# Transformer layer with two gated attention branches and a squared-ReLU feed-forward

A Trainium2 kernel in raw Bass, and a series of changes to it. Each change is traced through the code, then its result is given.

One core runs the whole layer as five hand-written engine programs: SP moves weights, constants and most of the spills, PE does the matmuls and transposes, and ACT, Pool and DVE do the elementwise work. Weights and activations are split into a high and a low part, and `three` adds three matmuls per product to keep precision. The PSUM banks have named roles: `GEMM` for projections, `SC` for scores, `TR` for transposes, `PV` for attention sums, and `RING`, which takes over the `SC` and `PV` banks, for the output projection and the second feed-forward product. Numbered lists (`TILES`, `BATCHES`, `SCORES`) give each work item an index. Counting semaphores such as `gemm_done`, `tr_done`, `tr_hi` and `tr_lo` order the engines by those indices, and `ln_done` counts normalised tiles.

## The inputs

The reference program's inputs, by name, type and shape:

~~~text
x: float32 [1, 1024, 1024]
ln_in_g: float32 [1024]
ln_in_b: float32 [1024]
rel_bias: float32 [32, 24]
w_in: float32 [1, 1024, 6400]
lambda_q1: float32 [1, 64]
lambda_k1: float32 [1, 64]
lambda_q2: float32 [1, 64]
lambda_k2: float32 [1, 64]
subln_g: float32 [1, 128]
sinks: float32 [1, 16]
w_branch_a: float32 [1, 1024, 1024]
w_branch_b: float32 [1, 1024, 1024]
w_out: float32 [1, 1024, 1024]
ln1_g: float32 [1, 1024]
ln1_b: float32 [1, 1024]
w_ff1: float32 [1, 1024, 4096]
w_ff2: float32 [1, 4096, 1024]
ln2_g: float32 [1, 1024]
ln2_b: float32 [1, 1024]
~~~

## The kernel

This version passes the check below. Parts that the changes do not touch are left out, as marked.

~~~python
import math
from contextlib import ExitStack
import numpy as np
import concourse.bass as bass
from concourse import mybir
F32 = mybir.dt.float32
F32R = mybir.dt.float32r
ALU = mybir.AluOpType
ACT = mybir.ActivationFunctionType
P = 128
SEQ = 1024
DM = 1024
KT = DM // P
NT = SEQ // P
HALF = 512
CHUNK = 64
HD = 64
A_HEADS = 8
B_HEADS = 16
B_PAIRS = B_HEADS // 2
BUCKETS = 32
D_FF = 4 * DM
FF_STEPS = D_FF // (2 * P)
ALPHA = 2.0 ** 0.25
EPS = 1e-5
MASKED = -1e30
LAMBDA_INIT = 0.2
SCALE = HD ** -0.5
LINE = 384
NEAR = 255
Q_A, K_A, V_A, Q_B, K_B, V_B, G_A, G_B = 0, 1024, 2048, 3072, 4096, 4224, 4352, 5376
TILES = ([(k, h) for h in range(A_HEADS) for k in ("qa", "ka", "va")]
# ... lines 33 to 35 left out
TILE = {t: n for n, t in enumerate(TILES)}
FREED_BY_ACT = ("va", "vb", "ga", "gb")
def freed(kind_by_act, group):
    return sum((TILES[g // 2][0] in FREED_BY_ACT) == kind_by_act for g in range(group + 1))
def count_of(kinds, group):
    return sum(TILES[g // 2][0] in kinds for g in range(group + 1))
BATCHES = []
# ... lines 43 to 51 left out
            BATCHES += [("pa", _h, _i - 1, b) for b in range(1 + (_i - 1) // 4)]
BATCHES += [("pa", A_HEADS - 1, NT - 1, b) for b in range(2)]
BATCHES += [("vb", 0, b) for b in range(2)]
BATCHES += [("pb", j, s, b) for j in range(B_PAIRS) for s in range(NT // 2) for b in range(2)]
BATCHES += [(kind, t, b) for kind in ("yb", "ya", "h1") for t in range(NT) for b in range(2)]
BATCH = {b: n for n, b in enumerate(BATCHES)}
SCORES = [("a", h, i, m, c) for h in range(A_HEADS) for i in range(NT) for c in range(1 + i // 4) for m in range(2)]
SCORES += [("b", j, s, m, 0) for j in range(B_PAIRS) for s in range(NT // 2) for m in range(2)]
SCORE = {s: n for n, s in enumerate(SCORES)}
HALVES = [1, 1, 1, 1, 2, 2, 2, 2]
def program(nc, x, ln_in_g, ln_in_b, rel_bias, w_in, lambda_q1, lambda_k1, lambda_q2, lambda_k2, subln_g, sinks,
            w_branch_a, w_branch_b, w_out, ln1_g, ln1_b, w_ff1, w_ff2, ln2_g, ln2_b, bucket_onehot, identity, out):
    h_spill = nc.dram_tensor("h_spill", (SEQ, DM), F32, kind="Internal").ap()
    o_spill = nc.dram_tensor("o_spill", (SEQ, DM), F32, kind="Internal").ap()
    mix_spill = nc.dram_tensor("mix_spill", (KT, P, SEQ), F32, kind="Internal").ap()
    bias_line = nc.dram_tensor("bias_line", (A_HEADS + B_HEADS, LINE), F32, kind="Internal").ap()
    bias_rows = nc.dram_tensor("bias_rows", (A_HEADS + B_HEADS, P, LINE), F32, kind="Internal").ap()
    with ExitStack() as ctx:
        def sb(name, shape, dt=F32):
            return ctx.enter_context(nc.sbuf_tensor(name, shape, dt))
        def sem(name):
            return ctx.enter_context(nc.semaphore(name))
# ... lines 74 to 121 left out
        neg_mean = small[:, 68:70]
        sink4 = small[:, 160:192].rearrange("p (j b m) -> p j b m", b=2, m=2)
        mx4, neg_max4, sums4, inv4, esink4 = (small[:, 192 + 8 * n:200 + 8 * n].rearrange("p (s c) -> p s c", s=2) for n in range(5))
        sq_sum = small[:, 72:136].rearrange("p (t h) -> p t h", h=A_HEADS)
        std = small[:, 136:138]
        banks = [ctx.enter_context(nc.psum_tensor(f"bank{i}", [P, HALF], F32)) for i in range(8)]
        GEMM, SC, TR, PV = banks[0:2], banks[2:5], banks[5:7], banks[7]
        RING = [banks[2], banks[3], banks[4], banks[7]]
        ln_in_loaded = sem("ln_in_loaded")
        table_loaded = sem("table_loaded")
        const_loaded = sem("const_loaded")
        x_loaded = [sem(f"x_loaded{t}") for t in range(NT)]
        raw_loaded = sem("raw_loaded")
        w_hi_done = sem("w_hi_done")
        w_lo_done = sem("w_lo_done")
        gemm_done = sem("gemm_done")
        freed_act = sem("freed_act")
        freed_dve = sem("freed_dve")
        qk_hi = sem("qk_hi")
# ... lines 141 to 189 left out
        lam_act = sem("lam_act")
        lam_dve = sem("lam_dve")
        eps_ready = sem("eps_ready")
        dve_chain = sem("dve_chain")
        act_chain = sem("act_chain")
        pool_chain = sem("pool_chain")
        stored = sem("stored")
        y_norm = sem("y_norm")
        sq_done = sem("sq_done")
        block = ctx.enter_context(nc.Block())
        def w_source(kind, n):
            cols = {"qa": Q_A, "ka": K_A, "va": V_A, "kb": K_B, "vb": V_B, "ga": G_A, "gb": G_B}
            if kind == "qb":
                src = w_in[0].rearrange("(t p) c -> p t c", p=P)
                return [(w_raw[:, :, g * HD:(g + 1) * HD],
                         src[:, :, Q_B + (n + 8 * g) * HD:Q_B + (n + 8 * g + 1) * HD]) for g in range(2)]
            if kind == "mb":
                return [(w_raw[g * HD:(g + 1) * HD, :, :],
                         w_branch_b[0, g * HALF:(g + 1) * HALF, n * P:(n + 1) * P].rearrange("(t p) c -> p t c", p=HD))
                        for g in range(2)]
            if kind in cols:
                src = w_in[0, :, cols[kind] + n * P:cols[kind] + (n + 1) * P]
            elif kind == "ma":
                src = w_branch_a[0, :, n * P:(n + 1) * P]
            else:
                src = w_ff1[0, :, n * P:(n + 1) * P]
            src = src.rearrange("(t p) c -> p t c", p=P)
            return [(w_raw[:, g * 4:g * 4 + 4, :], src[:, g * 4:g * 4 + 4, :]) for g in range(2)]
        def row(a):
            a = a if len(a.shape) == 1 else a[0]
            return a.partition_broadcast(P)
# ... lines 221 to 252 left out
            dst = hT if kind in ("h0", "h1") else y
            return [(dst[part][:, 4 * b:4 * b + 4, t * P:(t + 1) * P], bank[:, :, :])]
        @block.sync
        def _(sp):
            def load_weights(n):
                if n >= 1:
                    sp.wait_ge(w_lo_done, n)
                for dst, src in w_source(*TILES[n]):
                    sp.dma_start(dst, src).then_inc(raw_loaded, 16)
            def constants(signal, *pairs):
                for dst, src in pairs:
                    sp.dma_start(dst, src).then_inc(signal, 16)
            for t in range(NT):
                sp.dma_start(res[:, t, :], x[0, t * P:(t + 1) * P, :]).then_inc(x_loaded[t], 16)
                if t == 0:
                    sp.dma_start(ln_in[0], row(ln_in_g)).then_inc(ln_in_loaded, 16)
                    sp.dma_start(ln_in[1], row(ln_in_b)).then_inc(ln_in_loaded, 16)
                if t == 1:
                    constants(table_loaded, (ident[:, :], identity), (onehot, bucket_onehot), (table, rel_bias))
                if t == 2:
                    load_weights(0)
            constants(const_loaded, (sink, row(sinks)), (sub_g, subln_g.rearrange("o e -> e o")),
                      *[(lam_rows[:, n, :], row(a)) for n, a in enumerate((lambda_q1, lambda_k1, lambda_q2, lambda_k2))])
            load_weights(1)
            sp.wait_ge(line_sb_done, 1)
            sp.dma_start(bias_line, line_sb).then_inc(line_dram, 16)
            sp.wait_ge(line_dram, 16)
            for g in range(3):
                sp.dma_start(bias_rows[8 * g:8 * g + 8],
                             bass.AP(bias_line.tensor, 8 * g * LINE, [[LINE, 8], [0, P], [1, LINE]])).then_inc(rows_dram[g], 16)
            def skewed(head, first, n):
                return bass.AP(bias_rows.tensor, head * P * LINE + NEAR + first, [[LINE - 1, P], [1, n]])
            def load_bias_a(h):
                if h >= 2:
                    sp.wait_ge(scores_read, SCORE[("a", h - 1, 0, 0, 0)])
                sp.dma_start(bias_a[:, h % 2, SEQ - 2 * P:SEQ], skewed(h, -P, 2 * P)).then_inc(bias_loaded[h % 2], 16)
            def load_bias_b(j):
                if j >= 2:
                    sp.wait_ge(scores_read, SCORE[("b", j - 1, 0, 0, 0)])
                for m in range(2):
                    sp.dma_start(bias_b[:, j % 2, m, :], skewed(A_HEADS + j + 8 * m, -CHUNK, 192)).then_inc(bias_b_loaded[j % 2], 16)
            sp.wait_ge(rows_dram[0], 16)
            load_bias_a(0)
            for t in range(NT):
                sp.wait_ge(ln_done, t + 1)
                sp.dma_start(h_spill[t * P:(t + 1) * P, :], res[:, t, :]).then_inc(spilled, 16)
            for n in range(2, len(TILES)):
                kind, i = TILES[n]
# ... lines 301 to 311 left out
                if n >= 3 and TILES[n - 3][0] == "mb":
                    c = TILES[n - 3][1]
                    sp.wait_ge(freed_dve, freed(False, 2 * (n - 3) + 1))
                    sp.dma_start(mix_spill[c], mix[:, c % 4, :]).then_inc(mix_stored[c % 4], 16)
                    if c == 0:
                        for slot in range(4):
                            sp.wait_ge(o_stored[slot], 16 * A_HEADS * NT // 4)
                    sp.dma_start(res[:, c, :], o_spill[c * P:(c + 1) * P, :]).then_inc(o_loaded[c], 16)
                if kind == "ga" and i >= 4:
                    sp.wait_ge(mix_stored[i - 4], 32)
# ... lines 322 to 345 left out
                if kind == "ff" and i == 2:
                    sp.wait_ge(ln_done, 2 * NT)
                    sp.dma_start(ln_late[0], row(ln2_g)).then_inc(late_loaded, 16)
                    sp.dma_start(ln_late[1], row(ln2_b)).then_inc(late_loaded, 16)
            for t in range(NT):
                sp.wait_ge(ln_done, 2 * NT + t + 1)
                sp.dma_start(out[0, t * P:(t + 1) * P, :], res[:, t, :]).then_inc(stored, 16)
            sp.wait_ge(stored, 16 * NT)
            sp.wait_ge(spilled, 16 * NT)
# ... lines 355 to 358 left out
        def _(pe):
            def three(bank, lhs, rhs, start, stop):
                pe.matmul(bank, lhs[0], rhs[0], start=start, stop=False)
                pe.matmul(bank, lhs[0], rhs[1], start=False, stop=False)
                return pe.matmul(bank, lhs[1], rhs[0], start=False, stop=stop)
            def group(n, half, kts=range(KT)):
                g = 2 * n + half
                if kts[0] == 0:
                    pe.wait_ge(w_lo_done, n + 1)
                    if g >= 2:
                        act = TILES[(g - 2) // 2][0] in FREED_BY_ACT
                        pe.wait_ge(freed_act if act else freed_dve, freed(act, g - 2))
                right = y if TILES[n][0] in ("ma", "mb") else hT
                for t in kts:
                    mm = three(GEMM[g % 2][:, :], [a[:, n % 2, t, :] for a in w],
                               [a[:, t, half * HALF:(half + 1) * HALF] for a in right], t == 0, t == KT - 1)
                if kts[-1] == KT - 1:
                    mm.then_inc(gemm_done, 1)
            def transposes(batch):
                n = BATCH[batch]
                if n >= 2:
                    pe.wait_ge(tr_lo, n - 1)
                for at, src in probs_tiles(batch):
                    mm = pe.transpose(TR[n % 2][:, at * P:(at + 1) * P], src, ident[:, :])
                mm.then_inc(tr_done, 1)
            def scores(kind, h, i, c, pieces):
                units = [SCORE[(kind, h, i, m, c)] for m in range(2)]
                if units[1] >= 3:
                    pe.wait_ge(scores_read, units[1] - 2)
                for queries, keys, at in pieces:
                    for left, right in ((0, 0), (0, 1), (1, 0)):
                        for m in range(2):
                            rows = slice(m * HD, (m + 1) * HD)
                            mm = pe.matmul(SC[units[m] % 3][:, at:at + keys.stop - keys.start], q[left][rows, h % 2, queries],
                                           k[right][rows, h % 2 if kind == "a" else 0, keys], start=not (left or right), stop=left == 1)
                            if left == 1 and at == pieces[-1][2]:
                                mm.then_inc(scores_done, 1)
            pe.wait_ge(table_loaded, 3 * 16)
            pe.matmul(GEMM[0][0:A_HEADS + B_HEADS, 0:LINE], table, onehot, start=True, stop=True).then_inc(line_done, 1)
            for t in range(NT):
                pe.wait_ge(ln_done, t + 1)
                for b in range(2):
                    transposes(("h0", t, b))
                if t == 4:
                    pe.wait_ge(line_sb_done, 1)
                    pe.wait_ge(tr_lo, 8)
                    group(0, 0)
# ... lines 406 to 411 left out
            def attend_a(h, i):
                n = h * NT + i
                pe.wait_ge(tr_lo, BATCH[("pa", h, i, i // 4)] + 1)
                if n:
                    pe.wait_ge(pv_read, n)
                for t in range(i + 1):
                    pe.matmul(PV[:, 0:2 * P], pT[0][:, t, :], v_a[:, t, :, :], start=t == 0, stop=False)
                    mm = pe.matmul(PV[:, 0:P], pT[1][:, t, :], v_a[:, t, 0, :], start=False, stop=t == i)
                mm.then_inc(pv_done, 1)
            for h in range(A_HEADS):
                at = 0
                for i in range(NT):
                    if i == 0:
                        pe.wait_ge(freed_dve, freed(False, 2 * TILE[("ka", h)] + 1))
                    for c in range(1 + i // 4):
                        scores("a", h, i, c, [(slice(i * P, (i + 1) * P), slice(c * HALF, min((c + 1) * HALF, (i + 1) * P)), 0)])
                    prev = (h, i - 1) if i else (h - 1, NT - 1)
                    if prev[0] >= 0:
                        pe.wait_ge(probs_ready, prev[0] * NT + prev[1] + 1)
                        for b in range(1 + prev[1] // 4):
                            transposes(("pa",) + prev + (b,))
                    for _ in range(HALVES[i]):
                        n = 3 * (h + 1) + at // 4
                        group(n, at // 2 % 2, range(at % 2 * 4, at % 2 * 4 + 4))
                        at += 1
                    if prev[0] >= 0:
                        attend_a(*prev)
                    if i == 0:
                        pe.wait_ge(freed_act, freed(True, 2 * TILE[("va", h)] + 1))
                        for b in range(2):
                            transposes(("va", h, b))
# ... lines 443 to 499 left out
            for t in range(NT + 1):
                if t < NT:
                    for half in range(2):
                        if ring >= 4:
                            pe.wait_ge(ring_read, ring - 3)
                        for n in range(KT):
                            if ring == 0:
                                pe.wait_ge(wo_lo[n % 2], n // 2 + 1)
                            mm = three(RING[ring % 4][:, :], [a[:, n, t * P:(t + 1) * P] for a in hT],
                                       [a[:, n, half * HALF:(half + 1) * HALF] for a in y], n == 0, n == KT - 1)
                        mm.then_inc(ring_done, 1)
                        ring += 1
                if t >= 1:
                    pe.wait_ge(ln_done, NT + t)
                    for b in range(2):
                        transposes(("h1", t - 1, b))
            for s in range(FF_STEPS + 1):
                if s < FF_STEPS:
                    for n in range(2):
                        for half in range(2):
                            if s == 0 and n == 0:
                                pe.wait_ge(tr_lo, BATCH[("h1", 4 * half + 3, 1)] + 1)
                            group(TILE[("ff", 2 * s + n)], half)
                if s >= 1:
                    o = (s - 1) % 2
                    pe.wait_ge(u_lo, 4 * s)
                    pe.wait_ge(w2_lo, s)
                    for t in range(NT):
                        for half in range(2):
                            pe.wait_ge(ring_read, ring - 3)
                            for n in range(2):
                                mm = three(RING[ring % 4][:, :], [a[:, o, n, t * P:(t + 1) * P] for a in u],
# ... lines 532 to 535 left out
        def _(act):
            ticks = [0]
            splits = [0]
            def link(ins):
                ticks[0] += 1
                ins.then_inc(act_chain, 1)
                act.wait_ge(act_chain, ticks[0])
            def split_weights(upto):
                while splits[0] <= min(upto, len(TILES) - 1):
                    n = splits[0]
                    act.wait_ge(raw_loaded, 32 * (n + 1))
                    if n >= 2:
                        act.wait_ge(gemm_done, 2 * (n - 1))
                    act.activation(w[0][:, n % 2], w_raw[:, :, :], ACT.Copy).then_inc(w_hi_done, 1)
                    splits[0] += 1
            def batch_hi(batch, scale=1.0):
                act.wait_ge(tr_done, BATCH[batch] + 1)
                for dst, src in batch_views(batch, 0):
                    ins = act.activation(dst, src, ACT.Copy, scale=scale)
                ins.then_inc(tr_hi, 1)
            def group_hi(n, half):
# ... lines 557 to 561 left out
                if kind in ("qa", "qb"):
                    act.activation(q[0][:, h % 2, cols], src, ACT.Copy, scale=SCALE).then_inc(qk_hi, 1)
                elif kind in ("ka", "kb"):
                    act.activation(k[0][:, h % 2, cols], src, ACT.Copy).then_inc(qk_hi, 1)
                elif kind in ("va", "vb"):
                    act.activation(vT[:, cols], src, ACT.Copy).then_inc(freed_act, 1)
                else:
                    act.activation(res[:, h, cols], src, ACT.Sigmoid).then_inc(freed_act, 1)
            def root(n, t):
                act.wait_ge(var_ready, n + 1)
                act.activation(std[:, n % 2:n % 2 + 1], mean_var[:, 2 * (n % 2) + 1:2 * (n % 2) + 2], ACT.Sqrt, bias=eps).then_inc(std_done, 1)
                act.activation(res[:, t, :], res[:, t, :], ACT.Identity, bias=neg_mean[:, n % 2:n % 2 + 1]).then_inc(ln_centred, 1)
            act.wait_ge(eps_ready, 1)
            for t in range(NT):
                root(t, t)
                if t == 0:
                    act.wait_ge(line_done, 1)
                    act.activation(line_sb, GEMM[0][0:A_HEADS + B_HEADS, 0:LINE], ACT.Copy).then_inc(line_sb_done, 1)
                if t in (1, 2):
                    split_weights(t - 1)
                if t >= 2:
                    for b in range(2):
                        batch_hi(("h0", t - 2, b))
            for t in (NT - 2, NT - 1):
                for b in range(2):
                    batch_hi(("h0", t, b))
            act.wait_ge(lam_dve, 1)
            act.activation(lam_e[:, 2:4], lam_e[:, 0:2], ACT.Exp).then_inc(lam_act, 1)
            for n in range(3):
# ... lines 591 to 594 left out
            def store_rows(n):
                h, i = n // NT, n % NT
                act.wait_ge(o_scaled, n + 1)
                act.dma_start(o_spill[i * P:(i + 1) * P, h * P:(h + 1) * P], o_rows[:, n % 4, :]).then_inc(o_stored[n % 4], 16)
            def out_rows(n, h, i):
                act.wait_ge(pv_read, n + 1)
                act.wait_ge(inv_ready, n + 1)
                if n >= 4:
                    act.wait_ge(o_stored[n % 4], 16 * (n // 4))
                act.activation(o_rows[:, n % 4, :], o_sum[:, n % 2, 0:P], ACT.Copy, scale=inv[:, i % 2, 0:1]).then_inc(o_scaled, 1)
                if n >= 1:
                    act.wait_ge(sq_done, n)
                act.activation(unused[:, :], o_sum[:, n % 2, 0:P], ACT.Square, scale=inv[:, i % 2, 0:1],
                               accum_out=sq_sum[:, i, h:h + 1]).then_inc(sq_done, 1)
                if n >= 1:
                    store_rows(n - 1)
            def prev_a(h, i, steps=NT):
                return (h, i - 1) if i else (h - 1, steps - 1)
# ... lines 613 to 662 left out
            for b in range(2):
                batch_hi(("pb", B_PAIRS - 1, NT // 2 - 1, b))
            act.wait_ge(sq_done, A_HEADS * NT)
            act.activation(sq_sum[:, :, :], sq_sum[:, :, :], ACT.Sqrt, bias=eps, scale=1.0 / P).then_inc(y_norm, 1)
            for kind in ("b", "a"):
                for c in range(KT):
# ... lines 669 to 674 left out
                for c in range(KT):
                    split_weights(TILE[("m" + kind, c)] + 1)
                    if kind == "a":
                        for half in range(2):
                            act.wait_ge(mixed, 2 * c + half + 1)
                            cols = slice(half * HALF, (half + 1) * HALF)
                            act.activation(hT[0][:, c, cols], res[:, c, cols], ACT.Copy).then_inc(merged_hi, 1)
            act.wait_ge(gemm_done, 2 * TILE[("ma", KT - 1)] + 2)
            for n in range(KT):
                act.wait_ge(wo_loaded[n], 16)
                act.activation(y[0][:, n, :], mix[:, n % 4, :], ACT.Copy).then_inc(wo_hi, 1)
            for t in range(NT):
                root(NT + t, t)
# ... lines 688 to 697 left out
                    act.wait_ge(ring_done, 2 * NT + (s - 1) * 2 * NT)
                act.activation(w2[0][:, s % 2], w2_raw, ACT.Copy).then_inc(w2_hi, 1)
                for n in range(2):
                    split_weights(TILE[("ff", 2 * s + n)] + 1)
                    for half in range(2):
                        act.wait_ge(u_full_done, 4 * s + 2 * n + half + 1)
                        cols = slice(half * HALF, (half + 1) * HALF)
                        act.activation(u[0][:, s % 2, n, cols], u_full[:, n, cols], ACT.Copy).then_inc(u_hi, 1)
            for t in range(NT):
                root(2 * NT + t, t)
        @block.gpsimd
        def _(pool):
            ticks = [0]
            splits = [0]
            def link(ins):
                ticks[0] += 1
                ins.then_inc(pool_chain, 1)
                pool.wait_ge(pool_chain, ticks[0])
            def split_weights(upto):
                while splits[0] <= min(upto, len(TILES) - 1):
                    n = splits[0]
                    pool.wait_ge(w_hi_done, n + 1)
                    pool.tensor_tensor(w[1][:, n % 2], w_raw[:, :, :], w[0][:, n % 2].bitcast(F32), ALU.subtract).then_inc(w_lo_done, 1)
                    splits[0] += 1
            def gain(n, g, t):
                pool.wait_ge(ln_centred, n + 1)
                pool.tensor_tensor(res[:, t, :], res[:, t, :], g, ALU.mult).then_inc(ln_gain, 1)
            def bias_a_rest(h):
                slot = h % 2
                pool.wait_ge(bias_loaded[slot], 16 * (h // 2 + 1))
                pool.tensor_copy(bias_a[:, slot, 0:SEQ - 2 * P], bias_a[:, slot, SEQ - 2 * P:SEQ - 2 * P + 1].broadcast_to([P, SEQ - 2 * P])).then_inc(bias_ready, 1)
            pool.memset(eps, EPS).then_inc(eps_ready, 1)
            pool.wait_ge(ln_in_loaded, 32)
            for t in range(NT):
                gain(t, ln_in[0], t)
                if t in (1, 2):
                    split_weights(t - 1)
            bias_a_rest(0)
            for n in range(2, TILE[("gb", 1)] + 1):
                split_weights(n)
                kind, i = TILES[n]
                if kind == "qa" and i >= 1:
                    bias_a_rest(i)
                if kind == "vb":
                    pass
                j = n - TILE[("qb", 0)] - 2
                if n == TILE[("qb", 1)]:
                    pool.wait_ge(probs_ready, A_HEADS * NT)
                    pool.wait_ge(tr_done, BATCH[("pa", A_HEADS - 1, NT - 1, 1)] + 1)
                    pool.memset(s_b[:, :, :, :, 0:CHUNK], 0.0).then_inc(sb_zero, 1)
                if j >= 0:
                    for s in range(NT // 2):
                        o = j * NT // 2 + s
                        pool.wait_ge(pv_read, A_HEADS * NT + o + 1)
                        pool.wait_ge(inv_ready, A_HEADS * NT + o + 1)
                        pool.tensor_tensor(res[:, 2 * s:2 * s + 2, j * P:(j + 1) * P].rearrange("p b (m e) -> p b m e", m=2),
                                           o_sum[:, o % 2, :].rearrange("p (b m e) -> p b m e", b=2, m=2),
                                           inv4[:, o % 2, :].rearrange("p (b m) -> p b m", b=2).unsqueeze(3).broadcast_to([P, 2, 2, HD]),
                                           ALU.mult).then_inc(o_scaled, 1)
            for n in range(TILE[("gb", 2)], TILE[("ff", 0)] + 1):
                split_weights(n)
            for n in range(0, KT, 2):
                pool.wait_ge(wo_hi, n + 1)
                pool.tensor_tensor(y[1][:, n, :], mix[:, n % 4, :], y[0][:, n, :].bitcast(F32), ALU.subtract).then_inc(wo_lo[0], 1)
            pool.wait_ge(late_loaded, 32)
            for t in range(NT):
                gain(NT + t, ln_late[0], t)
            for s in range(FF_STEPS):
                pool.wait_ge(w2_hi, s + 1)
                pool.tensor_tensor(w2[1][:, s % 2], w2_raw, w2[0][:, s % 2].bitcast(F32), ALU.subtract).then_inc(w2_lo, 1)
                for n in range(2):
                    split_weights(TILE[("ff", 2 * s + n)] + 1)
                    for half in range(2):
                        pool.wait_ge(u_hi, 4 * s + 2 * n + half + 1)
                        cols = slice(half * HALF, (half + 1) * HALF)
                        pool.tensor_tensor(u[1][:, s % 2, n, cols], u_full[:, n, cols], u[0][:, s % 2, n, cols].bitcast(F32),
                                           ALU.subtract).then_inc(u_lo, 1)
            pool.wait_ge(late_loaded, 64)
            for t in range(NT):
                gain(2 * NT + t, ln_late[0], t)
        @block.vector
        def _(dve):
            ticks = [0]
            def link(ins):
                ticks[0] += 1
                ins.then_inc(dve_chain, 1)
                dve.wait_ge(dve_chain, ticks[0])
            def batch_lo(batch, scale=None):
                dve.wait_ge(tr_hi, BATCH[batch] + 1)
                for (dst, src), (hi, _) in zip(batch_views(batch, 1), batch_views(batch, 0)):
                    if scale is None:
                        ins = dve.tensor_tensor(dst, src, hi.bitcast(F32), ALU.subtract)
                    else:
                        ins = dve.scalar_tensor_tensor(dst, src, scale, hi.bitcast(F32), ALU.mult, ALU.subtract)
                ins.then_inc(tr_lo, 1)
            def qk_lo(n, half):
                kind, h = TILES[n]
                g = 2 * n + half
                dve.wait_ge(qk_hi, count_of(("qa", "ka", "kb", "qb"), g))
                cols = slice(half * HALF, (half + 1) * HALF)
                src = GEMM[g % 2][:, :]
                dst = q if kind in ("qa", "qb") else k
                hi = dst[0][:, h % 2, cols].bitcast(F32)
                dve.scalar_tensor_tensor(dst[1][:, h % 2, cols], src, SCALE if dst is q else 1.0, hi, ALU.mult, ALU.subtract).then_inc(freed_dve, 1)
            def moments(n, t):
                s = n % 2
                for half in range(2):
                    ins = dve.bn_stats(stats[:, 6 * half:6 * half + 6], res[:, t, half * HALF:(half + 1) * HALF])
                link(ins)
                link(dve.bn_aggr(mean_var[:, 2 * s:2 * s + 2], stats))
                dve.tensor_scalar(neg_mean[:, s:s + 1], mean_var[:, 2 * s:2 * s + 1], -1.0, None, ALU.mult).then_inc(var_ready, 1)
            def norm(n, t, shift):
                s = n % 2
                dve.wait_ge(std_done, n + 1)
                link(dve.reciprocal(rstd[:, s:s + 1], std[:, s:s + 1]))
                dve.wait_ge(ln_gain, n + 1)
                dve.scalar_tensor_tensor(res[:, t, :], res[:, t, :], rstd[:, s:s + 1], shift, ALU.mult, ALU.add).then_inc(ln_done, 1)
            for t in range(NT + 1):
                if t < NT:
# ... lines 817 to 819 left out
                    dve.wait_ge(ln_in_loaded, 32)
                if t >= 1:
                    norm(t - 1, t - 1, ln_in[1])
                if t >= 3:
                    for b in range(2):
                        batch_lo(("h0", t - 3, b))
            for t in (NT - 2, NT - 1):
                for b in range(2):
                    batch_lo(("h0", t, b))
            dve.wait_ge(const_loaded, 6 * 16)
            for m in range(2):
                ins = dve.tensor_tensor(lam_rows[:, 2 * m, :], lam_rows[:, 2 * m, :], lam_rows[:, 2 * m + 1, :], ALU.mult)
            link(ins)
            for m in range(2):
                ins = dve.reduce_sum(lam_e[:, m:m + 1], lam_rows[:, 2 * m, :], mybir.AxisListType.X)
            ins.then_inc(lam_dve, 1)
            dve.tensor_scalar(sub_g, sub_g, 1.0 - LAMBDA_INIT, None, ALU.mult)
            for b in range(2):
                dve.tensor_copy(sink4[:, :, b, :], sink.rearrange("p (m j) -> p j m", m=2))
# ... lines 839 to 844 left out
            def sum_halves(n):
# ... lines 846 to 848 left out
                if 2 <= n < A_HEADS * NT + 2:
                    dve.wait_ge(sq_done, min(n - 1, A_HEADS * NT))
                if n < A_HEADS * NT:
                    dve.tensor_reduce(o_sum[:, n % 2, 0:P], PV[:, 0:2 * P].rearrange("p (r e) -> p e r", r=2),
                                      mybir.AxisListType.X, ALU.add).then_inc(pv_read, 1)
                else:
                    dve.tensor_reduce(o_sum[:, n % 2, :].rearrange("p (c e) -> p c e", e=HD),
                                      PV[:, :].rearrange("p (c r e) -> p c e r", r=2, e=HD),
                                      mybir.AxisListType.X, ALU.add).then_inc(pv_read, 1)
            for h in range(A_HEADS):
                at = 0
# ... lines 860 to 948 left out
            def gated(kind, c, half, dst):
                g = 2 * TILE[(kind, c)] + half
                cols = slice(half * HALF, (half + 1) * HALF)
                dve.wait_ge(gemm_done, g + 1)
                dve.tensor_tensor(dst[:, c % 4 if dst is mix else c, cols], GEMM[g % 2][:, :], res[:, c, cols], ALU.mult).then_inc(freed_dve, 1)
            def merged_low(n):
                c, cols = n // 2, slice(n % 2 * HALF, (n % 2 + 1) * HALF)
                dve.wait_ge(merged_hi, n + 1)
                dve.tensor_tensor(hT[1][:, c, cols], res[:, c, cols], hT[0][:, c, cols].bitcast(F32), ALU.subtract).then_inc(merged_lo, 1)
# ... lines 958 to 980 left out
            for c in range(KT):
                for half in range(2):
# ... lines 983 to 986 left out
                    dve.wait_ge(freed_dve, freed(False, 2 * TILE[("ma", c)] + half))
                    dve.tensor_tensor(res[:, c, cols], res[:, c, cols], mix[:, c % 4, cols], ALU.add).then_inc(mixed, 1)
                    if c or half:
                        merged_low(2 * c + half - 1)
            merged_low(2 * KT - 1)
            for n in range(1, KT, 2):
                dve.wait_ge(wo_hi, n + 1)
                dve.tensor_tensor(y[1][:, n, :], mix[:, n % 4, :], y[0][:, n, :].bitcast(F32), ALU.subtract).then_inc(wo_lo[1], 1)
            ring = 0
            for t in range(NT):
                dve.wait_ge(res_loaded[t], 16)
                for half in range(2):
                    cols = slice(half * HALF, (half + 1) * HALF)
                    dve.wait_ge(ring_done, ring + 1)
                    dve.scalar_tensor_tensor(res[:, t, cols], res[:, t, cols], ALPHA, RING[ring % 4][:, :], ALU.mult, ALU.add).then_inc(ring_read, 1)
                    ring += 1
                dve.wait_ge(ring_read, ring)
                moments(NT + t, t)
                if t == 1:
# ... lines 1006 to 1015 left out
            for s in range(FF_STEPS + 1):
                if s < FF_STEPS:
                    for n in range(2):
                        for half in range(2):
# ... lines 1020 to 1022 left out
                            if s >= 1:
                                dve.wait_ge(u_lo, 4 * (s - 1) + 2 * n + half + 1)
                            dve.tensor_scalar(u_full[:, n, cols], GEMM[g % 2][:, :], 0.0, None, ALU.max).then_inc(freed_dve, 1)
                            dve.wait_ge(freed_dve, freed(False, g))
                            dve.tensor_tensor(u_full[:, n, cols], u_full[:, n, cols], u_full[:, n, cols], ALU.mult).then_inc(u_full_done, 1)
                if s >= 1:
                    for t in range(NT):
                        for half in range(2):
                            cols = slice(half * HALF, (half + 1) * HALF)
                            dve.wait_ge(ring_done, ring + 1)
                            if s == 1:
                                dve.scalar_tensor_tensor(res[:, t, cols], res[:, t, cols], ALPHA, RING[ring % 4][:, :], ALU.mult, ALU.add).then_inc(ring_read, 1)
                            else:
                                dve.tensor_tensor(res[:, t, cols], res[:, t, cols], RING[ring % 4][:, :], ALU.add).then_inc(ring_read, 1)
                            ring += 1
                        if s == FF_STEPS:
                            dve.wait_ge(ring_read, ring)
                            moments(2 * NT + t, t)
                            if t == 1:
                                dve.wait_ge(late_loaded, 64)
                            if t >= 1:
                                norm(2 * NT + t - 1, t - 1, ln_late[1])
            norm(3 * NT - 1, NT - 1, ln_late[1])
_INS = ['x', 'ln_in_g', 'ln_in_b', 'rel_bias', 'w_in', 'lambda_q1', 'lambda_k1', 'lambda_q2', 'lambda_k2', 'subln_g',
        'sinks', 'w_branch_a', 'w_branch_b', 'w_out', 'ln1_g', 'ln1_b', 'w_ff1', 'w_ff2', 'ln2_g', 'ln2_b']
def bucket_table():
    rel = np.arange(LINE) - NEAR
    half, exact = BUCKETS // 2, BUCKETS // 4
    n = np.abs(rel)
    far = np.log(np.maximum(n, 1).astype(np.float32) / np.float32(exact)) / np.float32(math.log(128 / exact))
    far = np.minimum(exact + (far * np.float32(half - exact)).astype(np.int32), half - 1)
    bucket = np.where(rel > 0, half, 0) + np.where(n < exact, n, far)
    return (np.arange(BUCKETS)[:, None] == bucket[None, :]).astype(np.float32)
def kernel(**inputs):
# ... lines 1057 to 1063 left out
    for name in _INS + list(constants):
        a = _np.ascontiguousarray(inputs[name] if name in inputs else constants[name])
        arrays[f"in_{name}_dram"] = a
        args.append(nc.dram_tensor(f"in_{name}_dram", a.shape, _mybir.dt.from_np(a.dtype), kind="ExternalInput").ap())
    args.append(nc.dram_tensor("out_0_dram", (1, SEQ, DM), _mybir.dt.float32, kind="ExternalOutput").ap())
# ... lines 1069 to 1072 left out
~~~

## The check

Each version is built for the chip and then run in the instruction-level simulator with its race detector on. The run must end, and the outputs must be finite and agree with the reference within bounds. A version can fail by a data race (a PSUM bank conflict among them), a semaphore race, a deadlock, NaN or inf, wrong values, a read of memory that it has not written, or a refusal by the build. The simulator fills memory that was never written with NaN and refuses most reads of bytes that still belong to an earlier tile.

## Change 1, to the kernel above

~~~diff
--- before.py
+++ after.py
@@ -509,14 +509,18 @@
                                        [a[:, n, half * HALF:(half + 1) * HALF] for a in y], n == 0, n == KT - 1)
                         mm.then_inc(ring_done, 1)
                         ring += 1
-                if t >= 1:
-                    pe.wait_ge(ln_done, NT + t)
+                if t >= 2:
+                    pe.wait_ge(ln_done, NT + t - 1)
                     for b in range(2):
-                        transposes(("h1", t - 1, b))
+                        transposes(("h1", t - 2, b))
             for s in range(FF_STEPS + 1):
                 if s < FF_STEPS:
                     for n in range(2):
                         for half in range(2):
+                            if s == 0 and n == 0 and half == 1:
+                                pe.wait_ge(ln_done, 2 * NT)
+                                for b in range(2):
+                                    transposes(("h1", NT - 1, b))
                             if s == 0 and n == 0:
                                 pe.wait_ge(tr_lo, BATCH[("h1", 4 * half + 3, 1)] + 1)
                             group(TILE[("ff", 2 * s + n)], half)
~~~

The PE program issues the h1 transposes one output-projection tile later, and those of the last tile between the two half groups of the first feed-forward weight tile. Two things are to be checked: whether the first half group can finish without any engine waiting on the delayed transposes, and whether the h1 batches still reach the TR banks in the order in which batch_hi and batch_lo take them.

Let N be the number of ("h1", 0, 0); batch ("h1", t, b) is then N + 2t + b. For half 0 PE waits for `tr_lo` at N + 8, and it has already waited for N + 12 before ("h1", 6, 1). Pool issues the split of ("ff", 0) ahead of the `wo_lo[0]` work that the first projection awaits. DVE's wait on `freed_dve` for the last "ma" tile precedes its `ring_read` loop. The half group reads hT columns 0 to 511, tiles 0 to 3, so it needs nothing from tile 7.

Inside the loop, the transposes of tile t, up to tile 5, now also follow the projection of tile t + 2. That waits for `ring_read` at 2t + 2, which DVE signals before tile t's norm, already demanded through `ln_done`. No cycle arises.

Passes 2 to 8 issue tiles 0 to 6, and the new branch runs once, for tile 7. Numbers N to N + 15 ascend once each, `TR[n % 2]` alternates, and `tr_done` matches `BATCH[batch] + 1`. Each bank's reuse waits for `tr_lo`, which follows `tr_hi`, so both readers have left it.

Verdict: it passes the check.

Result: the version passed the check.

## Change 2, on top of change 1

This one passes the check and is taken as given; a later change starts from it.

~~~diff
--- before.py
+++ after.py
@@ -196,6 +196,7 @@
         stored = sem("stored")
         y_norm = sem("y_norm")
         sq_done = sem("sq_done")
+        mean_ready = sem("mean_ready")
         block = ctx.enter_context(nc.Block())
         def w_source(kind, n):
             cols = {"qa": Q_A, "ka": K_A, "va": V_A, "kb": K_B, "vb": V_B, "ga": G_A, "gb": G_B}
@@ -269,7 +270,7 @@
                     sp.dma_start(ln_in[1], row(ln_in_b)).then_inc(ln_in_loaded, 16)
                 if t == 1:
                     constants(table_loaded, (ident[:, :], identity), (onehot, bucket_onehot), (table, rel_bias))
-                if t == 2:
+                if t == 4:
                     load_weights(0)
             constants(const_loaded, (sink, row(sinks)), (sub_g, subln_g.rearrange("o e -> e o")),
                       *[(lam_rows[:, n, :], row(a)) for n, a in enumerate((lambda_q1, lambda_k1, lambda_q2, lambda_k2))])
@@ -423,13 +424,16 @@
                 for i in range(NT):
                     if i == 0:
                         pe.wait_ge(freed_dve, freed(False, 2 * TILE[("ka", h)] + 1))
-                    for c in range(1 + i // 4):
+                    def block_a(c):
                         scores("a", h, i, c, [(slice(i * P, (i + 1) * P), slice(c * HALF, min((c + 1) * HALF, (i + 1) * P)), 0)])
+                    block_a(0)
                     prev = (h, i - 1) if i else (h - 1, NT - 1)
                     if prev[0] >= 0:
                         pe.wait_ge(probs_ready, prev[0] * NT + prev[1] + 1)
                         for b in range(1 + prev[1] // 4):
                             transposes(("pa",) + prev + (b,))
+                    if i >= 4:
+                        block_a(1)
                     for _ in range(HALVES[i]):
                         n = 3 * (h + 1) + at // 4
                         group(n, at // 2 % 2, range(at % 2 * 4, at % 2 * 4 + 4))
@@ -575,14 +579,22 @@
                 act.wait_ge(var_ready, n + 1)
                 act.activation(std[:, n % 2:n % 2 + 1], mean_var[:, 2 * (n % 2) + 1:2 * (n % 2) + 2], ACT.Sqrt, bias=eps).then_inc(std_done, 1)
                 act.activation(res[:, t, :], res[:, t, :], ACT.Identity, bias=neg_mean[:, n % 2:n % 2 + 1]).then_inc(ln_centred, 1)
+            def centre_last(t):
+                n = 2 * NT + t
+                act.wait_ge(mean_ready, t + 1)
+                act.activation(res[:, t, :], res[:, t, :], ACT.Identity, bias=neg_mean[:, n % 2:n % 2 + 1]).then_inc(ln_centred, 1)
+                act.wait_ge(ln_centred, n + 1)
+                act.activation(mix[:, 2, :], res[:, t, :], ACT.Square, accum_out=mean_var[:, 2 * (n % 2) + 1:2 * (n % 2) + 2]).then_inc(sq_done, 1)
+                act.wait_ge(sq_done, A_HEADS * NT + t + 1)
+                act.activation(std[:, n % 2:n % 2 + 1], mean_var[:, 2 * (n % 2) + 1:2 * (n % 2) + 2], ACT.Sqrt, bias=eps, scale=1.0 / DM).then_inc(std_done, 1)
             act.wait_ge(eps_ready, 1)
             for t in range(NT):
                 root(t, t)
                 if t == 0:
                     act.wait_ge(line_done, 1)
                     act.activation(line_sb, GEMM[0][0:A_HEADS + B_HEADS, 0:LINE], ACT.Copy).then_inc(line_sb_done, 1)
-                if t in (1, 2):
-                    split_weights(t - 1)
+                if t in (5, 7):
+                    split_weights(t // 6)
                 if t >= 2:
                     for b in range(2):
                         batch_hi(("h0", t - 2, b))
@@ -708,7 +720,7 @@
                         cols = slice(half * HALF, (half + 1) * HALF)
                         act.activation(u[0][:, s % 2, n, cols], u_full[:, n, cols], ACT.Copy).then_inc(u_hi, 1)
             for t in range(NT):
-                root(2 * NT + t, t)
+                centre_last(t)
         @block.gpsimd
         def _(pool):
             ticks = [0]
@@ -724,7 +736,7 @@
                     pool.tensor_tensor(w[1][:, n % 2], w_raw[:, :, :], w[0][:, n % 2].bitcast(F32), ALU.subtract).then_inc(w_lo_done, 1)
                     splits[0] += 1
             def gain(n, g, t):
-                pool.wait_ge(ln_centred, n + 1)
+                pool.wait_ge(ln_centred if n < 2 * NT else std_done, n + 1)
                 pool.tensor_tensor(res[:, t, :], res[:, t, :], g, ALU.mult).then_inc(ln_gain, 1)
             def bias_a_rest(h):
                 slot = h % 2
@@ -734,8 +746,9 @@
             pool.wait_ge(ln_in_loaded, 32)
             for t in range(NT):
                 gain(t, ln_in[0], t)
-                if t in (1, 2):
-                    split_weights(t - 1)
+                if t == 5:
+                    split_weights(0)
+            split_weights(1)
             bias_a_rest(0)
             for n in range(2, TILE[("gb", 1)] + 1):
                 split_weights(n)
@@ -1036,12 +1049,16 @@
                             dve.wait_ge(ring_done, ring + 1)
                             if s == 1:
                                 dve.scalar_tensor_tensor(res[:, t, cols], res[:, t, cols], ALPHA, RING[ring % 4][:, :], ALU.mult, ALU.add).then_inc(ring_read, 1)
+                            elif s < FF_STEPS:
+                                dve.tensor_tensor(res[:, t, cols], res[:, t, cols], RING[ring % 4][:, :], ALU.add).then_inc(ring_read, 1)
                             else:
-                                dve.tensor_tensor(res[:, t, cols], res[:, t, cols], RING[ring % 4][:, :], ALU.add).then_inc(ring_read, 1)
+                                dve.tensor_tensor_reduce(out=res[:, t, cols], in0=res[:, t, cols], in1=RING[ring % 4][:, :], scale=1.0, scalar=0.0,
+                                                         op0=ALU.add, op1=ALU.add, accum_out=stats[:, half:half + 1]).then_inc(ring_read, 1)
                             ring += 1
                         if s == FF_STEPS:
                             dve.wait_ge(ring_read, ring)
-                            moments(2 * NT + t, t)
+                            link(dve.tensor_tensor(stats[:, 2:3], stats[:, 0:1], stats[:, 1:2], ALU.add))
+                            dve.tensor_scalar(neg_mean[:, t % 2:t % 2 + 1], stats[:, 2:3], -1.0 / DM, None, ALU.mult).then_inc(mean_ready, 1)
                             if t == 1:
                                 dve.wait_ge(late_loaded, 64)
                             if t >= 1:
~~~

## Change 3, on top of change 2

~~~diff
--- before.py
+++ after.py
@@ -58,7 +58,7 @@
 SCORES = [("a", h, i, m, c) for h in range(A_HEADS) for i in range(NT) for c in range(1 + i // 4) for m in range(2)]
 SCORES += [("b", j, s, m, 0) for j in range(B_PAIRS) for s in range(NT // 2) for m in range(2)]
 SCORE = {s: n for n, s in enumerate(SCORES)}
-HALVES = [1, 1, 1, 1, 2, 2, 2, 2]
+HALVES = [2, 1, 1, 1, 1, 2, 2, 2]
 def program(nc, x, ln_in_g, ln_in_b, rel_bias, w_in, lambda_q1, lambda_k1, lambda_q2, lambda_k2, subln_g, sinks,
             w_branch_a, w_branch_b, w_out, ln1_g, ln1_b, w_ff1, w_ff2, ln2_g, ln2_b, bucket_onehot, identity, out):
     h_spill = nc.dram_tensor("h_spill", (SEQ, DM), F32, kind="Internal").ap()
@@ -736,7 +736,7 @@
                     pool.tensor_tensor(w[1][:, n % 2], w_raw[:, :, :], w[0][:, n % 2].bitcast(F32), ALU.subtract).then_inc(w_lo_done, 1)
                     splits[0] += 1
             def gain(n, g, t):
-                pool.wait_ge(ln_centred if n < 2 * NT else std_done, n + 1)
+                pool.wait_ge(ln_centred, n + 1)
                 pool.tensor_tensor(res[:, t, :], res[:, t, :], g, ALU.mult).then_inc(ln_gain, 1)
             def bias_a_rest(h):
                 slot = h % 2
~~~

HALVES is redistributed over the eight query blocks with the same sum, and gain on the Pool engine waits on ln_centred for every layer norm, the last included. Two things are to be checked: whether each half group's operands and GEMM bank are ready at its new place in the head loop, and whether the Square in centre_last reads res[:, t, :] before gain overwrites it.

The new HALVES adds up to 2 + 1 + 1 + 1 + 1 + 2 + 2 + 2 = 12, which is three weight tiles, two halves and two ranges of kt per head, as in the version it starts from. `at` therefore still visits each range once and in order. The waits on `w_lo_done` and on `freed_act` or `freed_dve` sit inside `group`, so they move with the call. No half group starts before its weights and its GEMM bank are ready.

In `centre_last` at t = 0, n is 16. The Identity writes `res[:, t, :]` and raises `ln_centred` to 17. ACT then waits for 17 and issues the Square, which reads `res[:, t, :]`. Pool's `gain` with n = 16 also waits for `ln_centred` at 17 and then multiplies `res[:, t, :]` in place.

One increment releases both. Nothing makes Pool wait for the Square, whose end shows in `sq_done` and, after the Sqrt, in `std_done`. Pool's write races ACT's read, and the variance can be summed from values that already carry the gain.

Verdict: it fails with a data race.

Result: the version failed with a data race.

~~~text
RaceCondition: Single-core race (core 0)
WRITE(res) without proper synchronization with prior op READ(res) which is Activation instruction #1069, but this WRITE is only synchronized with Activation instructions through #1068.
Prior Instruction I-13689 : ACT Activation wait:S[ln_centred]>=17 out=[dt.float32@mix_set+2048:[[4096, 128], [1, 1024]], dt.float32@small_set+25:[[240, 128], [1, 1]]] in=[dt.float32@res_set:[[8192, 128], [1, 1024]], 0, 1, 0] func=ActivationFunctionType.Square  update:S[sq_done]++1
Current Instruction I-14252 :  PL TensorTensor wait:S[ln_centred]>=17 out=[dt.float32@res_set:[[8192, 128], [1, 1024]]] in=[dt.float32@res_set:[[8192, 128], [1, 1024]], dt.float32@o_buf_set:[[1024, 128], [1, 1024]]] op=AluOpType.mult  update:S[ln_gain]++1
~~~

## Change 4, to the kernel above

~~~diff
--- before.py
+++ after.py
@@ -128,7 +128,6 @@
         GEMM, SC, TR, PV = banks[0:2], banks[2:5], banks[5:7], banks[7]
         RING = [banks[2], banks[3], banks[4], banks[7]]
         ln_in_loaded = sem("ln_in_loaded")
-        table_loaded = sem("table_loaded")
         const_loaded = sem("const_loaded")
         x_loaded = [sem(f"x_loaded{t}") for t in range(NT)]
         raw_loaded = sem("raw_loaded")
@@ -259,19 +258,19 @@
                     sp.wait_ge(w_lo_done, n)
                 for dst, src in w_source(*TILES[n]):
                     sp.dma_start(dst, src).then_inc(raw_loaded, 16)
-            def constants(signal, *pairs):
+            def constants(*pairs):
                 for dst, src in pairs:
-                    sp.dma_start(dst, src).then_inc(signal, 16)
+                    sp.dma_start(dst, src).then_inc(const_loaded, 16)
             for t in range(NT):
                 sp.dma_start(res[:, t, :], x[0, t * P:(t + 1) * P, :]).then_inc(x_loaded[t], 16)
                 if t == 0:
                     sp.dma_start(ln_in[0], row(ln_in_g)).then_inc(ln_in_loaded, 16)
                     sp.dma_start(ln_in[1], row(ln_in_b)).then_inc(ln_in_loaded, 16)
                 if t == 1:
-                    constants(table_loaded, (ident[:, :], identity), (onehot, bucket_onehot), (table, rel_bias))
+                    constants((ident[:, :], identity), (onehot, bucket_onehot), (table, rel_bias))
                 if t == 2:
                     load_weights(0)
-            constants(const_loaded, (sink, row(sinks)), (sub_g, subln_g.rearrange("o e -> e o")),
+            constants((sink, row(sinks)), (sub_g, subln_g.rearrange("o e -> e o")),
                       *[(lam_rows[:, n, :], row(a)) for n, a in enumerate((lambda_q1, lambda_k1, lambda_q2, lambda_k2))])
             load_weights(1)
             sp.wait_ge(line_sb_done, 1)
@@ -393,7 +392,7 @@
                                            k[right][rows, h % 2 if kind == "a" else 0, keys], start=not (left or right), stop=left == 1)
                             if left == 1 and at == pieces[-1][2]:
                                 mm.then_inc(scores_done, 1)
-            pe.wait_ge(table_loaded, 3 * 16)
+            pe.wait_ge(const_loaded, 3 * 16)
             pe.matmul(GEMM[0][0:A_HEADS + B_HEADS, 0:LINE], table, onehot, start=True, stop=True).then_inc(line_done, 1)
             for t in range(NT):
                 pe.wait_ge(ln_done, t + 1)
@@ -826,7 +825,7 @@
             for t in (NT - 2, NT - 1):
                 for b in range(2):
                     batch_lo(("h0", t, b))
-            dve.wait_ge(const_loaded, 6 * 16)
+            dve.wait_ge(const_loaded, 9 * 16)
             for m in range(2):
                 ins = dve.tensor_tensor(lam_rows[:, 2 * m, :], lam_rows[:, 2 * m, :], lam_rows[:, 2 * m + 1, :], ALU.mult)
             link(ins)
~~~

The semaphore table_loaded is removed, all nine constant loads signal const_loaded, and PE waits there for 3 * 16 and DVE for 9 * 16. Two things are to be checked: whether const_loaded at 3 * 16 implies that ident, onehot and table have all landed, and whether every other wait on const_loaded has a count that fits the merged total.

SP issues ident, onehot and table at t = 1, then the remaining x tiles, `load_weights(0)` and the other six constants. `load_weights(0)` skips its wait, because that is under `if n >= 1`. The first wait SP meets is on `w_lo_done` in `load_weights(1)`, behind all nine constant loads. The nine can thus be in flight at once on one semaphore, worth 144.

PE waits for 48. By the DMA page of the Trainium skill, completion is not first-in first-out per issuing engine, and a transfer's 16 counts need not arrive together, since its engines finish independently. Ident and onehot can give 32, table 10 and sink 6: that makes 48 with part of table still missing. So 48 does not mean that the first three loads have landed. The wait can be met by the later loads as well, which is a semaphore race, and the line matmul may then read stale table rows.

DVE's wait for 9 * 16 equals the full total, so only all nine complete loads reach it. That count fits; PE's partial count is what breaks.

Verdict: it fails with a semaphore race.

Result: the version failed with a semaphore race.

~~~text
SemaphoreRace: PE (I-567) waits for semaphore $101 const_loaded >= 48, which can be met by SP (I-58) (incremented it to 16), SP (I-59) (incremented it to 32), SP (I-60) (incremented it to 48) and also by SP (I-72) (incremented it to 112), SP (I-73) (incremented it to 128), SP (I-74) (incremented it to 144): on hardware the wait may pass after either.
~~~

## Change 5, to the kernel above

~~~diff
--- before.py
+++ after.py
@@ -259,19 +259,19 @@
                     sp.wait_ge(w_lo_done, n)
                 for dst, src in w_source(*TILES[n]):
                     sp.dma_start(dst, src).then_inc(raw_loaded, 16)
-            def constants(signal, *pairs):
+            def constants(*pairs):
                 for dst, src in pairs:
-                    sp.dma_start(dst, src).then_inc(signal, 16)
+                    sp.dma_start(dst, src).then_inc(const_loaded, 16)
             for t in range(NT):
                 sp.dma_start(res[:, t, :], x[0, t * P:(t + 1) * P, :]).then_inc(x_loaded[t], 16)
                 if t == 0:
                     sp.dma_start(ln_in[0], row(ln_in_g)).then_inc(ln_in_loaded, 16)
                     sp.dma_start(ln_in[1], row(ln_in_b)).then_inc(ln_in_loaded, 16)
                 if t == 1:
-                    constants(table_loaded, (ident[:, :], identity), (onehot, bucket_onehot), (table, rel_bias))
+                    constants((ident[:, :], identity), (onehot, bucket_onehot), (table, rel_bias))
                 if t == 2:
                     load_weights(0)
-            constants(const_loaded, (sink, row(sinks)), (sub_g, subln_g.rearrange("o e -> e o")),
+            constants((sink, row(sinks)), (sub_g, subln_g.rearrange("o e -> e o")),
                       *[(lam_rows[:, n, :], row(a)) for n, a in enumerate((lambda_q1, lambda_k1, lambda_q2, lambda_k2))])
             load_weights(1)
             sp.wait_ge(line_sb_done, 1)
@@ -393,7 +393,7 @@
                                            k[right][rows, h % 2 if kind == "a" else 0, keys], start=not (left or right), stop=left == 1)
                             if left == 1 and at == pieces[-1][2]:
                                 mm.then_inc(scores_done, 1)
-            pe.wait_ge(table_loaded, 3 * 16)
+            pe.wait_ge(const_loaded, 3 * 16)
             pe.matmul(GEMM[0][0:A_HEADS + B_HEADS, 0:LINE], table, onehot, start=True, stop=True).then_inc(line_done, 1)
             for t in range(NT):
                 pe.wait_ge(ln_done, t + 1)
@@ -826,7 +826,7 @@
             for t in (NT - 2, NT - 1):
                 for b in range(2):
                     batch_lo(("h0", t, b))
-            dve.wait_ge(const_loaded, 6 * 16)
+            dve.wait_ge(const_loaded, 9 * 16)
             for m in range(2):
                 ins = dve.tensor_tensor(lam_rows[:, 2 * m, :], lam_rows[:, 2 * m, :], lam_rows[:, 2 * m + 1, :], ALU.mult)
             link(ins)
~~~

All nine constant loads now signal const_loaded, on which PE waits for 3 * 16 and DVE for 9 * 16, while table_loaded stays declared. Two things are to be checked: whether no wait remains on table_loaded, which these loads no longer signal, and whether PE's count can be reached only by the complete loads of ident, onehot and table.

The printed uses of table_loaded were its declaration, the call at t = 1 and PE's wait before the line matmul. The call now signals const_loaded through `constants`, and PE waits on const_loaded. The declaration is left with neither a signal nor a wait in these lines, so it blocks nothing. DVE's 9 * 16 = 144 is the sum of all nine loads and can be met only when each is complete.

PE's count is 3 * 16 = 48 on the same semaphore. Nothing holds back the six loads of sink, sub_g and lam_rows until PE has passed: between the two `constants` calls SP only issues x tiles and `load_weights(0)`, which waits for nothing. Each load adds its 16 piece by piece, as its DMA engines finish, and a later load may finish pieces before an earlier one.

So ident, onehot, table and sink may have given 12 each. That is 48 with ident incomplete. PE's wait can be satisfied by either set of loads, a semaphore race, and the `ident` operand of the transposes is then not guaranteed.

Verdict: it fails with a semaphore race.

Result: the version failed with a semaphore race.

~~~text
SemaphoreRace: PE (I-567) waits for semaphore $102 const_loaded >= 48, which can be met by SP (I-58) (incremented it to 16), SP (I-59) (incremented it to 32), SP (I-60) (incremented it to 48) and also by SP (I-72) (incremented it to 112), SP (I-73) (incremented it to 128), SP (I-74) (incremented it to 144): on hardware the wait may pass after either.
~~~
